# A change to a kernel

A Trainium2 kernel in raw Bass. Each change is traced through the code before it is run; then its result is given, and at the end why.

## The inputs

From the reference program:

~~~python
D_MODEL = 1024
BATCH = 1
SEQ = 512
DEPTH = 1
CTX_LEN = 256
GRID_W = 64
N_SUBLAYERS = 3
D_FF = 2816
FFN_HALF = 0.5
GLA_HEADS = 4
GLA_DK = 64
GLA_DV = 128
GLA_GATE_RANK = 16
GLA_GATE_NORMALIZER = 16.0
HGRN_HEADS = 4
HGRN_DK = 128
HGRN_DV = 128
GLA_QK = GLA_HEADS * GLA_DK
GLA_V = GLA_HEADS * GLA_DV
HGRN_K = HGRN_HEADS * HGRN_DK
HGRN_V = HGRN_HEADS * HGRN_DV
MIX_WIDTH = GLA_V + HGRN_V
IN_SPLITS = (GLA_QK, GLA_QK, GLA_V, GLA_V, GLA_GATE_RANK, GLA_GATE_RANK, HGRN_K, HGRN_K, HGRN_K, HGRN_V, HGRN_V)
IN_WIDTH = sum(IN_SPLITS)
CHUNK = 32
LN_EPS = 1e-5
NORM_EPS = 1e-6
POS_THETA = 10000.0
DN_ALPHA = (2.0 * DEPTH) ** 0.25
DN_BETA = (8.0 * DEPTH) ** -0.25
kernel_name = "hybrid_gla_hgrn2_dit_layer"
_drawn_inputs = setup_inputs
def setup_inputs(seed: int = 0) -> dict:
    key = jax.random.key(seed)
    ks = jax.random.split(key, 24)
    f32 = jnp.float32
    def w(k, shape, fan_in, scale=1.0):
        return jax.random.normal(k, shape, f32) * (scale * fan_in ** -0.5)
    def noise(k, shape, scale):
        return jax.random.normal(k, shape, f32) * scale
    n_mod = 3 * N_SUBLAYERS
    return {
        "x": jax.random.normal(ks[0], (BATCH, SEQ, D_MODEL), f32),
        "c": jax.random.normal(ks[1], (BATCH, D_MODEL), f32),
        "ctx": jax.random.normal(ks[2], (BATCH, CTX_LEN, D_MODEL), f32),
        "c_ctx": jax.random.normal(ks[3], (D_MODEL,), f32),
        "w_ada": w(ks[4], (DEPTH, D_MODEL, n_mod * D_MODEL), D_MODEL, 0.5),
        "b_ada": noise(ks[5], (DEPTH, n_mod * D_MODEL), 0.02),
        "ln_gain": 1.0 + noise(ks[6], (DEPTH, N_SUBLAYERS, D_MODEL), 0.05),
        "ln_bias": noise(ks[7], (DEPTH, N_SUBLAYERS, D_MODEL), 0.02),
        "ffn1_w_in": w(ks[8], (DEPTH, D_MODEL, 2 * D_FF), D_MODEL),
        "ffn1_w_out": w(ks[9], (DEPTH, D_FF, D_MODEL), D_FF, DN_BETA),
        "w_mix_in": w(ks[10], (DEPTH, D_MODEL, IN_WIDTH), D_MODEL),
        "gla_a2_fwd": w(ks[11], (DEPTH, GLA_GATE_RANK, GLA_QK), GLA_GATE_RANK),
        "gla_a2_bwd": w(ks[12], (DEPTH, GLA_GATE_RANK, GLA_QK), GLA_GATE_RANK),
        "gla_a_bias_fwd": noise(ks[13], (DEPTH, GLA_QK), 0.1),
        "gla_a_bias_bwd": noise(ks[14], (DEPTH, GLA_QK), 0.1),
        "hgrn_lb_logits": noise(ks[15], (2, DEPTH + 1, HGRN_K), 0.1),
        "gla_norm_gain": 1.0 + noise(ks[16], (DEPTH, GLA_DV), 0.05),
        "hgrn_norm_gain": 1.0 + noise(ks[17], (DEPTH, HGRN_DV), 0.05),
        "w_mix_out": w(ks[18], (DEPTH, MIX_WIDTH, D_MODEL), MIX_WIDTH, DN_BETA),
        "ffn2_w_in": w(ks[19], (DEPTH, D_MODEL, 2 * D_FF), D_MODEL),
        "ffn2_w_out": w(ks[20], (DEPTH, D_FF, D_MODEL), D_FF, DN_BETA),
    }
def setup_inputs(seed=0):
    import zlib
    import numpy as np
    out = dict(_drawn_inputs(seed))
    spreads = {}
    factors = {'ctx': 7.275,
     'c_ctx': 8.0,
     'b_ada': 5.222,
     'gla_a2_fwd': 3.587,
     'gla_a_bias_fwd': 8.0,
     'gla_a_bias_bwd': 8.0,
     'hgrn_lb_logits': 8.0,
     'gla_norm_gain': 8.0,
     'hgrn_norm_gain': 8.0}
    for name, (base, spread) in spreads.items():
        noise = np.random.default_rng([zlib.crc32(name.encode()), seed]).standard_normal(out[name].shape)
        drawn = base * np.exp(spread * noise) if base else spread * noise
        out[name] = jnp.asarray(drawn.astype(out[name].dtype))
    for name, factor in factors.items():
        out[name] = (out[name] * factor).astype(out[name].dtype)
    return out
~~~

## The kernel

This version passes the check below. Parts that the changes do not touch are left out, as marked.

~~~python
from contextlib import ExitStack
import concourse.bass as bass
from concourse import mybir
F32 = mybir.dt.float32
F32R = mybir.dt.float32r
I32 = mybir.dt.int32
ALU = mybir.AluOpType
ACT = mybir.ActivationFunctionType
P = 128
D = 1024
KT = D // P
FF = 2816
CTX, SEQ = 256, 512
TOK = CTX + SEQ
TT = TOK // 128
TC, TL = CTX // P, SEQ // P
CHUNK = 32
CPT = P // CHUNK
HALF = 64
NH = SEQ // HALF
W = 512
# ... lines 22 to 29 stand in the diff
GROUPS = [("G", 0), ("G", 1), ("H", 0), ("H", 1), ("H", 2), ("H", 3)]
FFN_PARTS = {"L1": (11, 11), "C": (22,), "L2": (11, 11)}
OUT_STEPS = {11: (3, 4, 4), 22: (4, 4, 4, 4, 3, 3)}
# ... lines 33 to 49 left out
    for g, (kind, _) in enumerate(GROUPS):
# ... lines 51 to 58 left out
def last_out_job(key):
    tag, part, half, _ = key
# ... lines 61 to 84 left out
PRE = counted([("ctx", 0, i) for i in range(TC)] + [("lat", 1, i) for i in range(TL)]
# ... lines 86 to 88 left out
STAT = counted([("pre", "lat", 0, i) for i in range(TL)] + [("pre", "ctx", 0, i) for i in range(TC)]
# ... lines 90 to 112 left out
def build(nc, t, out):
    with ExitStack() as ctx:
        def sb(name, shape, dt=F32, where=ctx):
            return where.enter_context(nc.sbuf_tensor(name, shape, dt))
        def sem(name):
            return ctx.enter_context(nc.semaphore(name))
# ... lines 119 to 121 left out
        xl = sb("xl", [P, TL, D])
        ident = sb("ident", [P, P])
        ones = sb("ones", [P, P])
        cols = sb("cols", [P, N_ROWS])
# ... lines 126 to 130 left out
        c_cols = sb("c_cols", [P, KT, CHUNK])
        quad_sum = sb("quad_sum", [P, 2])
        stats = sb("stats", [P, 12])
        last_stats = sb("last_stats", [P, TL, 12])
        mv = sb("mv", [P, TL + TC, 2])
        std = sb("std", [P, TL + TC])
        rstd = sb("rstd", [P, TL + TC])
        eps_ln = sb("eps_ln", [P, 1])
        eps_rms = sb("eps_rms", [P, 1])
        smask = sb("smask", [P, SEQ], mybir.dt.bfloat16)
        amask = sb("amask", [P, 2, P], I32)
        a2 = [sb(f"a2_{d}", [96, 256], F32R) for d in range(2)]
        dn = [sb(f"dn{d}", [P, NH]) for d in range(2)]
        fq = [sb(f"fq{d}", [P, NH]) for d in range(2)]
# ... lines 145 to 151 stand in the diff
            w_lo = [sb(f"w_lo{s}", [P, SLOT], F32R, s0) for s in range(2)]
            gain_bias_b = sb("gain_bias_b", [P, 2, D], F32, s0)
            gate_b = sb("gate_b", [P, D], F32, s0)
            xn = sb("xn", [P, D], F32, s0)
            hfull0 = sb("hfull", [P, KT, P], F32, s0)
            with ExitStack() as s3:
# ... lines 158 to 161 left out
                with ExitStack() as s1:
                    ada_slots = [ada_block] + [sb(f"ada_block{i}", [P, KT, 256], F32, s1) for i in range(1, 4)]
                    rows = sb("rows", [P, P], F32, s1)
                    prow = sb("prow", [8, W], F32, s1)
                    pcol = sb("pcol", [P, W], F32, s1)
                    tri = sb("tri", [P, 2, P], F32, s1)
                    xnT = sb("xnT", [P, KT, SEQ], F32, s1)
                with ExitStack() as s1:
                    hid_lat = [sb(f"hid_{x}_lat", [P, 11, W], F32R, s1) for x in ("hi", "lo")]
                with ExitStack() as s1:
                    hid_ctx = [sb(f"hid_{x}_ctx", [P, 22, CTX], F32R, s1) for x in ("hi", "lo")]
# ... lines 173 to 176 left out
                with ExitStack() as s1:
                    hid_last = [sb(f"hid_{x}_last", [P, 11, W], F32R, s1) for x in ("hi", "lo")]
# ... lines 179 to 183 left out
        for block in (xc, gain_bias_b):
            ada_slots.append(block[:, :, :].rearrange("p a (b c) -> p (a b) c", c=256))
        sums = small[:, 0:3 * (TL + TC)].rearrange("p (a b) -> p a b", b=3)
# ... lines 187 to 193 stand in the diff
                for s in range(2):
                    dst.append(sb(f"half_{kind}{s}", [P, SLOT // 2], dt, s2))
                    beside.append(sb(f"beside_{kind}{s}", [P, SLOT // 2], F32, s2))
            X0, L, K, EX = (b[:, 0:TOK] for b in beside[0:4])
            CS = [b[:, TOK:TOK + CTX] for b in beside[0:2]]
            B, C = (beside[4][:, i * SEQ:(i + 1) * SEQ] for i in range(2))
            Q = [beside[5][:, i * SEQ:(i + 1) * SEQ] for i in range(2)]
            def per_direction(d):
                return (sb(f"tail{d}", [P, TOK], F32, s2), sb(f"tail_u{d}", [P, 3 * P], F32, s2),
                        sb(f"kinv{d}", [P, SEQ], F32, s2), sb(f"qdec{d}", [P, SEQ], F32, s2),
                        sb(f"qstate{d}", [P, SEQ], F32, s2))
# ... lines 205 to 209 left out
            mT = sb("mT", [P, KT, SEQ], F32, s2)
            vtok = sb("vtok", [P, TT, D], F32, s2)
            set1 = per_direction(1)
            gates = [sb(f"gate{i}", [P, SEQ], F32, s2) for i in range(4)]
            lr = sb("lr", [96, TOK], F32R, s2)
            SQ = sb("squares", [P, SEQ], F32, s2)
        TAIL, TAILU, KINV, QDEC, QST = zip(set0, set1)
        TAILX = [TAIL[d][:, CTX:TOK] for d in range(2)]
        second_att = mT[:, 6, :].rearrange("p (a b) -> p a b", b=P)
        ps = ctx.enter_context(nc.psum_tensor("ps", [P, 8, W], F32))
# ... lines 220 to 226 stand in the diff
        def stat_col(what, i):
            return i if what == "lat" else TL + i
# ... lines 229 to 241 left out
        def ada_slot(m):
            return ada_slots[m % ADA_SLOTS if m < ADA_FIRST else 0]
# ... lines 244 to 247 left out
        def h_cols(q):
            what, _, i = list(PRE)[q]
# ... lines 250 to 288 left out
        def weights(i):
            narrow, s = JOBS[i][0] in ("mix", "early"), slot_of(i)
            raw, hi, lo = (v_raw, v_hi, v_lo) if narrow else (w_raw, w_hi, w_lo)
            if JOBS[i] == ("LR",):
                return (raw[i % 2][:, 0:KT * 32],) + tuple(x[s][:, 0:KT * 96] for x in (hi, lo))
            return tuple(x[:, 0:weight_size(i)] for x in (raw[i % 2], hi[s], lo[s]))
        def split_views(i):
            raw, hi, lo = weights(i)
            if JOBS[i] != ("LR",):
                return raw, hi, lo
            raw = raw.rearrange("p (k c) -> p k c", c=32).unsqueeze(2).to_broadcast([P, KT, 3, 32])
            return (raw,) + tuple(x.rearrange("p (k u c) -> p k u c", u=3, c=32) for x in (hi, lo))
# ... lines 301 to 303 left out
        s_czero = sem("c_columns_zeroed")
        s_quad = sem("quadrant_sum_ready")
        s_const = sem("constants_loaded")
        s_x = [sem(f"x{i}_loaded") for i in range(TL)]
        s_smask = sem("scan_mask_loaded")
        s_ctx = sem("context_loaded")
        s_pos = sem("position_columns_added")
# ... lines 311 to 317 stand in the diff
        s_xnT = sem("first_turned_tokens_taken")
        s_fada = sem("first_ada_products_done")
# ... lines 320 to 323 left out
        s_loaded = [sem(f"slot{s}_loaded") for s in range(2)]
        s_hi = [sem(f"slot{s}_hi_ready") for s in range(3)]
        s_lo = [sem(f"slot{s}_lo_ready") for s in range(3)]
        s_done = [sem(f"slot{s}_products_done") for s in range(3)]
        s_sum = sem("centred_squares_summed")
        s_ada_first = [sem(f"ada_slot{i}_loaded") for i in range(ADA_SLOTS)]
        s_ada_loaded = sem("ada_loaded")
        s_ada_done = sem("ada_products_done")
# ... lines 332 to 337 stand in the diff
        s_lbe = sem("lb_exp_ready")
        s_own = sem("vector_chain")
        s_scale = sem("scale_ready")
        s_stat = sem("stats_ready")
# ... lines 342 to 419 left out
        w1i = t["ffn1_w_in"].rearrange("(k p) n -> p k n", p=P)
# ... lines 421 to 425 left out
        wad = t["w_ada"].rearrange("(k p) n -> p k n", p=P)
# ... lines 427 to 439 left out
        def _(sp):
            def load(i):
                key, s = JOBS[i], i % 2
                raw = weights(i)[0]
                if i >= 2:
                    sp.wait_ge(s_lo[slot_of(i - 2)], USES[i - 2] + 1)
                if key[0] == "V" and key[1] == 0:
                    pass
                if key[1:2] == ("in",):
                    tag, _, part, j = key
                    c0 = (sum(FFN_PARTS[tag][:part]) + j) * P
                    src = w2i if tag == "L2" else w1i
# ... lines 452 to 459 stand in the diff
                    k0, kk = out_k(tag, part, step)
                    k0 += sum(FFN_PARTS[tag][:part])
                    src, c0, width = (w2o if tag == "L2" else w1o), half * W, W
                elif key[0] == "V":
                    src, k0, kk, c0, width = wmi, 4 * key[2], 4, (C_GV, C_RI)[key[1]], W
                elif key[0] == "LR":
                    src, k0, kk, c0, width = wmi, 0, KT, C_LR, 32
                elif key[0] == "mix":
                    src, k0, kk, c0, width = wmi, 0, KT, mix_column(key[1], key[2]), P
                elif key[0] == "early":
                    src, k0, kk, c0, width = wmo, 2 * key[1], 2, 0, W
                else:
                    src, k0, kk, c0, width = wmo, 4 * key[2], 4, key[1] * W, W
                dst = raw.rearrange("p (k c) -> p k c", c=width)
                mid = (kk + 1) // 2
                for a, b in ((0, mid), (mid, kk)):
                    sp.dma_start(dst[:, a:b, :], src[:, k0 + a:k0 + b, c0:c0 + width]).then_inc(s_loaded[s], 16)
            def gain_bias(s):
                for dst, name in ((gain_b, "ln_gain"), (bias_b, "ln_bias")):
                    sp.dma_start(dst[:, :], t[name][s:s + 1, :].broadcast_to([P, D])).then_inc(s_gb, 16)
            def tokens(i):
                sp.dma_start(xl[:, i, :], t["x"][i * P:(i + 1) * P, :]).then_inc(s_x[i], 16)
            tokens(0)
            sp.dma_start(pcol[:, :], t["k_pcol"]).then_inc(s_pcol, 16)
            tokens(1)
            for row, n, name in ((R_BADA, 72, "b_ada"), (R_LB, 16, "hgrn_lb_logits"), (R_GAIN, 1, "gla_norm_gain"),
                                 (R_GAIN + 1, 1, "hgrn_norm_gain")):
# ... lines 487 to 496 stand in the diff
                    sp.wait_ge(s_ex, n2(len(GROUPS) - 1, 1))
                load(i)
                if i == 3:
                    sp.wait_ge(s_fada, ADA_SLOTS)
                    for j in range(TC):
                        sp.dma_start(xc[:, j, :], t["ctx"][j * P:(j + 1) * P, :]).then_inc(s_ctx, 16)
                    sp.dma_start(smask[:, :], t["k_smask"][:, 0:SEQ]).then_inc(s_smask, 16)
                    gain_bias(0)
                if key == ("mo", 0, 1):
                    sp.wait_ge(s_o, ATT[len(GROUPS) - 1, 0, KT - 1] + 1)
                    gain_bias(1)
                if key == ("L2", "in", 0, 6):
                    sp.wait_ge(s_xnew, POST["lat", 1, TL - 1] + 1)
                    gain_bias(2)
            for i in range(TL):
                sp.wait_ge(s_xnew, POST["lat", 2, i] + 1)
                sp.dma_start(out[i * P:(i + 1) * P, :], xl[:, i, :]).then_inc(s_out, 16)
            sp.wait_ge(s_out, 16 * TL)
        @block.gpsimd
        def _(pool):
            def ada(m):
                if m > ADA_FIRST and for_latent_alone(m - 1):
# ... lines 519 to 529 stand in the diff
                nc.gpsimd.tensor_tensor(xl[:, i, W:D], xl[:, i, W:D], pcol[:, :], ALU.add).then_inc(s_pos, 1)
            nc.gpsimd.memset(c_cols[:, :, :], 0.0).then_inc(s_czero, 1)
# ... lines 532 to 547 stand in the diff
                ada(m)
            pool.wait_ge(s_h, PRE["ctx", 1, TC - 1] + 1)
            for d in range(2):
# ... lines 551 to 558 left out
            for ab in range(2):
                i = JOB["V", 1, ab]
                pool.wait_ge(s_lo[slot_of(i)], USES[i] + 1)
            nc.gpsimd.memset(CS[0][:, CTX - 1:CTX], 0.0).then_inc(s_attz, 1)
            nc.gpsimd.memset(CS[1][:, 0:1], 0.0).then_inc(s_attz, 1)
            def plus_one(g, name):
# ... lines 565 to 567 left out
                nc.gpsimd.tensor_scalar(buf, buf, BIG, 1.0, ALU.min, ALU.add).then_inc(s_sc, 1)
# ... lines 569 to 580 left out
            for g, (kind, _) in enumerate(GROUPS):
# ... lines 582 to 588 left out
                elif nxt == "H":
# ... lines 590 to 592 left out
                if g == 2:
                    pool.wait_ge(s_U, n2(1, 1))
                    nc.gpsimd.memset(vtok[:, 0, 0:SEQ], 0.0).then_inc(s_attz, 1)
        @block.scalar
        def _(act):
            def wait_done(i):
                act.wait_ge(s_done[slot_of(i)], USES[i] + 1)
            def split_hi(i):
                if i >= len(JOBS):
# ... lines 602 to 608 stand in the diff
                    act.wait_ge(s_tailu, n2(len(GROUPS) - 1, 1))
                nc.scalar.activation(hi, raw, ACT.Copy).then_inc(s_hi[s], 1)
            def std_of(what, stream, s, a, b):
                act.wait_ge(s_stat, STAT[what, stream, s, b - 1] + 1)
                c = stat_col(stream, 0)
                nc.scalar.activation(std[:, c + a:c + b], mv[:, c + a:c + b, 1], ACT.Sqrt, bias=eps_ln[:, :]
                                     ).then_inc(s_std, 1)
            def centred_std(what, stream, s, i):
                c, n = stat_col(stream, i), STAT[what, stream, s, i]
                act.wait_ge(s_stat, n + 1)
                nc.scalar.activation(between_sq[:, :], x_of(stream, i), ACT.Square, bias=mv[:, c, 0:1], scale=-1.0,
                                     accum_out=mv[:, c, 1:2]).then_inc(s_sum, 1)
                act.wait_ge(s_sum, n - STAT["post", "ctx", 0, 0] + 1)
                nc.scalar.activation(std[:, c:c + 1], mv[:, c, 1:2], ACT.Sqrt, bias=eps_ln[:, :], scale=1.0 / D
                                     ).then_inc(s_std, 1)
            def modulate(q, k0=0, k1=KT):
# ... lines 625 to 632 left out
                for k in range(k0, k1):
                    ins = nc.scalar.activation(h_full(q)[:, k, :], ps[:, turn_banks(q)[k // 4], (k % 4) * P:(k % 4 + 1) * P],
                                               ACT.Identity, bias=mods[:, (3 * s + 1) * KT + k, v:v + 1],
                                               scale=scale1[:, k, v:v + 1])
                if k1 == KT:
                    ins.then_inc(s_mod, 1)
            def high_part(q):
                act.wait_ge(s_mod, q + 1)
                nc.scalar.activation(h_hi[:, :, h_cols(q)], h_full(q), ACT.Copy).then_inc(s_hhi, 1)
            def gate_rows(n, tiles_before):
# ... lines 643 to 645 left out
                nc.scalar.activation(gate_b[:, :].rearrange("p (a b) -> p a b", b=W), ps[:, b:b + 2, :], ACT.Copy,
                                     scale=1.0 if n == 2 else 0.5).then_inc(s_gate, 1)
            def ffn(tag):
# ... lines 649 to 651 left out
                for part, tiles in enumerate(FFN_PARTS[tag]):
                    for j in range(tiles):
# ... lines 654 to 660 left out
                        nc.scalar.activation(hid_hi[:, j, :], glu[:, j % 2, 0:n], ACT.Copy).then_inc(s_hidhi, 1)
# ... lines 662 to 668 left out
            def between(tag, b):
# ... lines 670 to 677 left out
                if tag == "C":
# ... lines 679 to 681 left out
                    if b == 14:
                        std_of("pre", "lat", 1, 0, TL)
# ... lines 684 to 690 left out
                        nc.scalar.preload_act_table_set("sqrt_and_others")
                        gate_rows(1, Y["L1", 1, 1, TL - 1] + 1)
                if tag == "L2" and b == 8:
# ... lines 694 to 703 stand in the diff
                                 ).then_inc(s_silu_c, 1)
            nc.scalar.preload_act_table_set("sqrt_and_others")
            act.wait_ge(s_zero, 1)
            def take_turned(i):
                act.wait_ge(s_fturned, i + 1)
# ... lines 709 to 733 stand in the diff
            nc.scalar.activation(small[:, 16:32], small[:, 16:32], ACT.Exp).then_inc(s_lbe, 1)
            act.wait_ge(s_zero, 8)
# ... lines 736 to 739 left out
            for i in range(TC):
                centred_std("pre", "ctx", 1, i)
# ... lines 742 to 745 left out
            def v_tile(v, tile):
# ... lines 747 to 751 left out
                nc.scalar.activation(vtok[:, tile, v * W:(v + 1) * W], ps[:, bank, :], ACT.Copy).then_inc(s_vev, 1)
# ... lines 753 to 761 left out
            nc.scalar.activation(lr[:, 0:CTX], ps[0:96, 1, 0:CTX], ACT.Copy).then_inc(s_lrhi, 1)
# ... lines 763 to 765 left out
            def forget_exp(g, d):
# ... lines 767 to 770 left out
                nc.scalar.activation(X0[:, 0:CTX], ps[:, 1, 0:CTX], ACT.Exp, scale=-1.0).then_inc(s_e, 1)
            def forget_sigmoid(g, d):
# ... lines 773 to 775 left out
                nc.scalar.activation(X0, X0, ACT.Exp, scale=-1.0).then_inc(s_sig, 1)
# ... lines 777 to 780 left out
            def gla_abs(g, d):
                act.wait_ge(s_z, Z[g, d] + 1)
                act.wait_ge(s_ld, n2(g, d) - 1)
                bias = cols[:, R_GBIAS + 2 * d + g:R_GBIAS + 2 * d + g + 1]
                nc.scalar.activation(X0[:, CTX:TOK], ps[:, 0, :], ACT.Abs, bias=bias)
                nc.scalar.activation(X0[:, 0:CTX], ps[:, 1, 0:CTX], ACT.Abs, bias=bias).then_inc(s_abs, 1)
            def gla_log(g, d):
                act.wait_ge(s_abs, Z[g, d] + 1)
                nc.scalar.activation(X0, X0, ACT.Exp, scale=-1.0).then_inc(s_ez, 1)
                act.wait_ge(s_ez, Z[g, d] + 1)
                nc.scalar.activation(X0, X0, ACT.Ln, bias=1.0).then_inc(s_lz, 1)
            def decays(g, d):
# ... lines 793 to 796 left out
                nc.scalar.activation(QDEC[d][:, :], C, ACT.Exp, scale=sc).then_inc(s_eq, 1)
                nc.scalar.activation(KINV[d][:, :], C, ACT.Exp, scale=-sc).then_inc(s_ei, 1)
                act.wait_ge(s_df, n2(g, d))
                nc.scalar.activation(EX[:, 0:CTX], CS[d], ACT.Exp, scale=sc)
                nc.scalar.activation(EX[:, CTX:TOK], EX[:, CTX:TOK], ACT.Exp, scale=sc).then_inc(s_ex, 1)
# ... lines 802 to 804 left out
                nc.scalar.activation(em[d][:, :], B[:, mid:mid + 1], ACT.Exp, scale=sc).then_inc(s_fac, 1)
# ... lines 806 to 817 left out
            def inverse_rms(g):
                for hd, _, _ in heads_of(g):
                    act.wait_ge(s_ms, hd + 1)
                    nc.scalar.activation(squares_of(hd), ps[:, ms_bank(g, hd), :], ACT.Ln, bias=eps_rms[:, :],
                                         scale=1.0 / P).then_inc(s_lnms, 1)
# ... lines 823 to 957 left out
        def _(dve):
# ... lines 959 to 965 left out
            def split_lo(i):
                if i >= len(JOBS):
                    return
                s, n = slot_of(i), USES[i]
                raw, hi, lo = split_views(i)
                dve.wait_ge(s_hi[s], n + 1)
                if waits_for_tails(i):
                    dve.wait_ge(s_tailu, n2(len(GROUPS) - 1, 1))
                nc.vector.tensor_tensor(lo, raw, hi.bitcast(F32), ALU.subtract).then_inc(s_lo[s], 1)
# ... lines 975 to 989 left out
            def ada_out(m):
                dve.wait_ge(s_ada_turned, m + 1 - ADA_FIRST)
                b, n = ADA_SEQ[m], 1 if for_latent_alone(m) else 2
                bias = cols[:, 2 * b:2 * b + 2].unsqueeze(2).to_broadcast([P, 2, n])
# ... lines 994 to 1075 left out
            def ffn(tag, gate):
# ... lines 1077 to 1080 left out
                for part, tiles in enumerate(FFN_PARTS[tag]):
                    for j in range(tiles):
# ... lines 1083 to 1092 left out
                        nc.vector.tensor_tensor(hf, ps[:, hidden_bank(tag, part, j) + 1, 0:n], hf, ALU.mult).then_inc(s_hf, 1)
# ... lines 1094 to 1115 left out
                                        post_center("lat", 2, tile)
                                        post_scale("lat", 2, tile)
# ... lines 1118 to 1127 left out
            def between(tag, b):
# ... lines 1129 to 1140 left out
                if tag == "C":
# ... lines 1142 to 1149 left out
                    if b in (11, 12):
                        statistics("pre", "lat", 1, b - 11)
                    if b in (12, 13):
                        statistics("pre", "lat", 1, b - 10)
                    if b == 13:
                        scale_of(1)
                    if b in (17, 19, 21, 23):
# ... lines 1157 to 1188 stand in the diff
                                        ALU.add).then_inc(s_scale, 1)
            def first_low(k):
# ... lines 1191 to 1214 stand in the diff
            ex = small[:, 16:32].rearrange("p (d l h) -> p d l h", d=2, l=2)
            dve.wait_ge(s_cols, 1)
            link(nc.vector.tensor_tensor(lb[:, :, :], lg[:, :, 0, :], lg[:, :, 1, :], ALU.max))
            nc.vector.tensor_tensor(ex[:, :, 0, :], lg[:, :, 0, :], lb[:, :, :], ALU.subtract)
            nc.vector.tensor_tensor(ex[:, :, 1, :], lg[:, :, 1, :], lb[:, :, :], ALU.subtract).then_inc(s_lbd, 1)
            dve.wait_ge(s_ones, 16)
            for d in range(2):
                src, dst = (ident[:, :], tri[:, d, :]) if d == 0 else (ident[:, ::-1], tri[:, d, ::-1])
                ins = nc.vector.tensor_tensor_scan(dst, ones[:, :], src, 0.0, ALU.mult, ALU.add)
# ... lines 1224 to 1226 left out
            link(nc.vector.tensor_tensor(lb1[:, :, :], ex[:, :, 0, :], ex[:, :, 1, :], ALU.add))
            link(nc.vector.reciprocal(lb1[:, :, :], lb1[:, :, :]))
            link(nc.vector.tensor_tensor(lb[:, :, :], ex[:, :, 0, :], lb1[:, :, :], ALU.mult))
            link(nc.vector.tensor_scalar(lb1[:, :, :], lb[:, :, :], -1.0, 1.0, ALU.mult, ALU.add))
# ... lines 1231 to 1238 left out
            for v in range(2):
                for ab in range(2):
                    split_lo(JOB["V", v, ab] + 2)
                if v == 0:
# ... lines 1243 to 1246 left out
                    for d in range(2):
                        nc.vector.tensor_tensor(a2[d][32:64, :], SQ[32:64, d * 256:(d + 1) * 256],
                                                a2[d][32:64, :].bitcast(F32), ALU.subtract).then_inc(s_a2split, 1)
# ... lines 1250 to 1254 left out
            def forget_plus_one(g, d):
                dve.wait_ge(s_e, FG[g, d] + 1)
                nc.vector.tensor_scalar(X0, X0, BIG, 1.0, ALU.min, ALU.add).then_inc(s_e1, 1)
            def forget(g, d):
                n = GROUPS[g][1]
                dve.wait_ge(s_sig, FG[g, d] + 1)
                nc.vector.tensor_scalar(X0, X0, lb1[:, d, n:n + 1], lb[:, d, n:n + 1], ALU.mult, ALU.add).then_inc(s_f, 1)
                dve.wait_ge(s_f, FG[g, d] + 1)
                dve.wait_ge(s_tail, n2(g, d) - 1)
                nc.vector.tensor_scalar(K, X0, -1.0, 1.0, ALU.mult, ALU.add).then_inc(s_kf, 1)
            def gla_min(g, d):
                dve.wait_ge(s_abs, Z[g, d] + 1)
                dve.wait_ge(s_tail, n2(g, d) - 1)
                bias = cols[:, R_GBIAS + 2 * d + g:R_GBIAS + 2 * d + g + 1]
                nc.vector.tensor_scalar(EX[:, CTX:TOK], ps[:, 0, :], bias, 0.0, ALU.add, ALU.min)
                nc.vector.tensor_scalar(EX[:, 0:CTX], ps[:, 1, 0:CTX], bias, 0.0, ALU.add, ALU.min).then_inc(s_zm, 1)
            def gla_log_decay(g, d):
# ... lines 1272 to 1274 left out
                nc.vector.tensor_tensor(L, EX, X0, ALU.subtract).then_inc(s_ld, 1)
            def scans(g, d):
# ... lines 1277 to 1285 left out
                src, dst = (L[:, 1:CTX][:, ::-1], CS[0][:, 0:CTX - 1][:, ::-1]) if d == 0 else (L[:, 0:CTX - 1], CS[1][:, 1:CTX])
# ... lines 1287 to 1502 left out
        def _(pe):
# ... lines 1504 to 1507 left out
            def ready(i):
                pe.wait_ge(s_lo[slot_of(i)], USES[i] + 1)
            def project(i, width, c, m, cells, k0=0, k1=KT):
                hi, lo = (x.rearrange("p (k c) -> p k c", c=width) for x in weights(i)[1:])
# ... lines 1512 to 1516 left out
            def ada(m):
                if for_latent_alone(m):
                    return
                pe.wait_ge(s_ada_loaded, 16 * (m - ADA_FIRST + 1))
                if m > ADA_FIRST:
                    pe.wait_ge(s_ada_out, m - ADA_FIRST)
                else:
                    pe.wait_ge(s_frow, ADA_FIRST)
                for k in range(KT):
                    q0 = (k % CPT) * CHUNK
                    ins = nc.tensor.matmul(ada_row_ps[q0:q0 + CHUNK, :], c_cols[:, k, :], ada_slot(m)[:, k, :],
                                           start=k < CPT, stop=k >= KT - CPT)
                ins.then_inc(s_ada_done, 1)
# ... lines 1530 to 1579 left out
            def out_half(tag, part, half, b):
# ... lines 1581 to 1585 left out
                for s in range(steps):
                    i = JOB[tag, "out", part, half, s]
                    k0, kk = out_k(tag, part, s)
                    hi, lo = (x.rearrange("p (k c) -> p k c", c=W) for x in weights(i)[1:])
# ... lines 1590 to 1620 left out
            def last_half():
# ... lines 1622 to 1626 left out
                for s, tile in LAST_ORDER:
                    i = JOB["L2", "out", part, half, s]
                    k0, kk = out_k("L2", part, s)
                    hi, lo = (x.rearrange("p (k c) -> p k c", c=W) for x in weights(i)[1:])
# ... lines 1631 to 1671 left out
            def first_ada(m):
                pe.wait_ge(s_ada_first[m % ADA_SLOTS], 16 * (m // ADA_SLOTS + 1))
                if m >= 2:
                    pe.wait_ge(s_frow, m - 1)
                for k in range(KT):
                    q0 = (k % CPT) * CHUNK
                    ins = nc.tensor.matmul(first_row_ps[m % 2][q0:q0 + CHUNK, :], c_cols[:, k, :], ada_slot(m)[:, k, :],
# ... lines 1679 to 1692 stand in the diff
                pe.wait_ge(s_fxn, i + 1)
                if i >= 2:
                    pe.wait_ge(s_xnT, i - 1)
                for k in range(KT):
                    ins = nc.tensor.transpose(ps[:, FIRST_TURN[i % 2] + k // 4, (k % 4) * P:(k % 4 + 1) * P],
                                              first_xn[i % 2][:, k * P:(k + 1) * P], ident[:, :])
# ... lines 1699 to 1742 stand in the diff
            pe.wait_ge(s_h, PRE["ctx", 0, TC - 1] + 1)
            ffn("C")
            for v in range(2):
                a_b = [JOB["V", v, ab] for ab in range(2)]
                for tiles in (range(TC, TT), range(TC)):
                    for ab, i in enumerate(a_b):
                        hi, lo = (x.rearrange("p (k c) -> p k c", c=W) for x in weights(i)[1:])
                        ready(i)
# ... lines 1751 to 1818 left out
            def turn_tails(g, d):
# ... lines 1820 to 1827 left out
                for j in range(5):
# ... lines 1829 to 1833 left out
                    dst = ps[:, 4, j * P:(j + 1) * P] if j < 4 else ps[:, 5, 0:P]
                    ins = nc.tensor.transpose(dst, src, ident[:, :])
                ins.then_inc(s_T, 1)
            def attention(g, d, hd):
                _, p0, pn = heads_of(g)[[h[0] for h in heads_of(g)].index(hd)]
# ... lines 1839 to 1851 left out
                for c in range(0, SEQ, P):
                    ins = nc.tensor.matmul(ps[a0:a0 + HALF, bank, c + b0:c + b0 + HALF], TAILX[d][rows_h, c + a0:c + a0 + HALF],
                                           QDEC[d][rows_h, c + b0:c + b0 + HALF], start=True, stop=True,
                                           skip_group_check=True)
                ins.then_inc(s_att, 1)
            def attention_pair(g, d):
# ... lines 1858 to 1868 left out
                for c in range(0, SEQ, P):
                    for hd, p0, pn in heads_of(g):
                        ins = nc.tensor.matmul(ps[a0:a0 + HALF, att_bank(g, hd), c + b0:c + b0 + HALF],
                                               TAILX[d][p0:p0 + pn, c + a0:c + a0 + HALF],
                                               QDEC[d][p0:p0 + pn, c + b0:c + b0 + HALF], start=True, stop=True,
                                               skip_group_check=True)
# ... lines 1875 to 1886 left out
            def readout_states(g, d):
# ... lines 1888 to 1892 left out
                for tile in range(TL):
                    c = slice(tile * P, (tile + 1) * P)
                    for hd, p0, pn in heads_of(g):
                        ins = nc.tensor.matmul(ps[:, o_bank(g, hd), c], St[p0:p0 + pn, order(d).index(tile), :],
                                               QST[d][p0:p0 + pn, c], start=d == 0 and tile == 0, stop=d == 1,
                                               skip_group_check=True)
# ... lines 1899 to 1975 left out
            def merged_product(key, tiles):
                i = JOB[key]
                half, k0, n = (0, 2 * key[1], 2) if key[0] == "early" else (key[1], 4 * key[2], 4)
                hi, lo = (x.rearrange("p (k c) -> p k c", c=W) for x in weights(i)[1:])
# ... lines 1980 to 2045 left out
    prow, pcol = position_rows()
# ... lines 2047 to 2076 left out
~~~

## The check

Each version is built for the chip and then run in the instruction-level simulator with its race detector on. The run must end, and the outputs must be finite and agree with the reference within bounds. A version can fail by a data race, a semaphore race, a deadlock, NaN or inf, wrong values, a read of memory that it has not written, or a refusal by the build. The simulator fills memory that was never written with NaN and refuses most reads of bytes that still belong to an earlier tile.

## Change 1, to the kernel above

~~~diff
--- before.py
+++ after.py
@@ -22,8 +22,8 @@
 ALPHA = 2.0 ** 0.25
 C_GQ, C_GK, C_GV, C_GG, C_LR = 0, 256, 512, 1024, 1536
 C_RQ, C_RFF, C_RFB, C_RI, C_RG = 1568, 2080, 2592, 3104, 3616
-R_BADA, R_GBIAS, R_LB, R_GAIN, R_C = 0, 72, 76, 92, 94
-N_ROWS = 110
+R_BADA, R_GBIAS, R_LB, R_GAIN, R_C = 0, 72, 76, 92, 96
+N_CONST, N_ROWS = 94, 112
 SLOT = 8 * 256
 ADA_FIRST, ADA_BLOCKS, ADA_SLOTS = 8, 36, 6
 ADA_SEQ = [0, 4, 1, 5, 2, 6, 3, 7] + list(range(8, ADA_BLOCKS))
@@ -145,7 +145,7 @@
         fu = [sb(f"fu{d}", [P, NH]) for d in range(2)]
         em = [sb(f"em{d}", [P, 1]) for d in range(2)]
         dec = [sb(f"dec{d}", [P, TL]) for d in range(2)]
-        sb("w_offset", [P, 120])
+        sb("w_offset", [P, 118])
         with ExitStack() as s0:
             w_raw = [sb(f"w_raw{s}", [P, SLOT], F32, s0) for s in range(2)]
             w_hi = [sb(f"w_hi{s}", [P, SLOT], F32R, s0) for s in range(2)]
@@ -187,7 +187,6 @@
         mod_k = hfull0[:, :, :].rearrange("p (a b) c -> p a (b c)", a=2)
         first_row = glu[:, 0, :]
         first_xn = xn[:, :], hfull0[:, :, :].rearrange("p a b -> p (a b)")
-        spread = gate_b[0:8, 0:SEQ]
         with ExitStack() as s2:
             v_raw, v_hi, v_lo, beside = [], [], [], []
             for kind, (dst, dt) in (("raw", (v_raw, F32)), ("hi", (v_hi, F32R)), ("lo", (v_lo, F32R))):
@@ -220,7 +219,7 @@
         ada_row_ps = ps[:, 7, 0:256]
         ada_ps = ps[:, 7, 256:260].rearrange("p (a b) -> p a b", b=2)
         first_row_ps = [ps[:, b, 0:256] for b in (7, 4)]
-        first_ada_ps = ps[:, 5, 0:8].rearrange("p (u a b) -> p u a b", u=2, b=2)
+        first_ada_ps = [ps[:, b, 0:8].rearrange("p (u a b) -> p u a b", u=2, b=2) for b in (3, 5, 5, 5)]
         cols_ps = ps[:, 4, 256:256 + N_ROWS]
         def x_of(what, i):
             return xl[:, i, :] if what == "lat" else xc[:, i, :]
@@ -311,7 +310,12 @@
         s_prow = sem("identity_and_position_rows_loaded")
         s_pcol = sem("position_columns_loaded")
         s_ones = sem("ones_loaded")
-        s_spread = sem("row_spreader_ready")
+        s_crow = sem("conditions_loaded")
+        s_ccols = sem("condition_columns_ready")
+        s_w = sem("first_weight_pieces_loaded")
+        s_whi = [sem(f"first_weights{j}_hi_pieces_ready") for j in range(2)]
+        s_wlo = [sem(f"first_weights{j}_lo_pieces_ready") for j in range(2)]
+        s_nb = sem("first_scales_and_offsets_ready")
         s_posps = sem("position_rows_spread")
         s_fxn = sem("first_tokens_normalized")
         s_fturned = sem("first_tokens_turned")
@@ -332,6 +336,7 @@
         s_ada_out = sem("ada_evacuated")
         s_ada_row = sem("ada_rows_or_sums_taken")
         s_ada_turned = sem("ada_rows_turned")
+        s_ccols_ps = sem("condition_columns_turned")
         s_cols_ps = sem("cols_turned")
         s_cols = sem("cols_ready")
         s_silu_c = sem("silu_c_ready")
@@ -452,8 +457,6 @@
                     dst = raw.rearrange("p (k u c) -> p k u c", u=2, c=P)
                     for u in range(2):
                         sp.dma_start(dst[:, :, u, :], src[:, :, u * FF + c0:u * FF + c0 + P]).then_inc(s_loaded[s], 16)
-                        if (i, u) == (1, 0):
-                            sp.dma_start(ones[:, :], t["k_ones"]).then_inc(s_ones, 16)
                     return
                 if key[1:2] == ("out",):
                     tag, _, part, half, step = key
@@ -487,10 +490,18 @@
                 sp.dma_start(rows[row:row + n, :], t[name]).then_inc(s_const, 16)
             for i in range(2, TL):
                 tokens(i)
-            load(0)
-            load(1)
-            for m in range(ADA_SLOTS):
-                sp.wait_ge(s_ada_first[m], 32 if m + ADA_SLOTS < ADA_FIRST else 16)
+            for pair in range(4):
+                for m in (2 * pair, 2 * pair + 1):
+                    if m >= ADA_SLOTS:
+                        sp.wait_ge(s_fada, m + 1 - ADA_SLOTS)
+                    b = ADA_SEQ[m]
+                    sp.dma_start(ada_slot(m)[:, :, :], wad[:, :, b * 256:(b + 1) * 256]).then_inc(s_ada_first[m % ADA_SLOTS], 16)
+                for j in range(2):
+                    dst = weights(j)[0].rearrange("p (k u c) -> p k u c", u=2, c=P)
+                    for u in range(2):
+                        sp.dma_start(dst[:, 2 * pair:2 * pair + 2, u, :],
+                                     w1i[:, 2 * pair:2 * pair + 2, u * FF + j * P:u * FF + (j + 1) * P]).then_inc(s_w, 16)
+            sp.dma_start(ones[:, :], t["k_ones"]).then_inc(s_ones, 16)
             for i in range(2, len(JOBS)):
                 key = JOBS[i]
                 if waits_for_tails(i):
@@ -519,11 +530,11 @@
                     pool.wait_ge(s_ada_row, m - ADA_FIRST)
                 elif m > ADA_FIRST:
                     pool.wait_ge(s_ada_done, m - ADA_FIRST)
-                elif m >= ADA_SLOTS:
-                    pool.wait_ge(s_fada, m + 1 - ADA_SLOTS if m < ADA_FIRST else ADA_FIRST)
+                else:
+                    pool.wait_ge(s_fada, ADA_FIRST)
                 b = ADA_SEQ[m]
                 pool.dma_start(ada_slot(m)[:, :, :], wad[:, :, b * 256:(b + 1) * 256]
-                               ).then_inc(s_ada_first[m % ADA_SLOTS] if m < ADA_FIRST else s_ada_loaded, 16)
+                               ).then_inc(s_ada_loaded, 16)
             def positions(i):
                 pool.wait_ge(s_x[i], 16)
                 pool.wait_ge(s_pcol, 16)
@@ -532,16 +543,11 @@
             nc.gpsimd.memset(eps_ln[:, :], 1e-5).then_inc(s_zero, 1)
             for i in range(TL):
                 positions(i)
-            pool.wait_ge(s_ones, 16)
-            for m in range(ADA_SLOTS):
-                ada(m)
             nc.gpsimd.memset(eps_rms[:, :], 1e-6).then_inc(s_zero, 1)
             for d in range(2):
                 nc.gpsimd.memset(fq[d][:, :], 1.0).then_inc(s_zero, 1)
                 nc.gpsimd.memset(fu[d][:, :], 1.0).then_inc(s_zero, 1)
                 nc.gpsimd.memset(dn[d][:, :], 0.0).then_inc(s_zero, 1)
-            for m in range(ADA_SLOTS, ADA_FIRST):
-                ada(m)
             pool.wait_ge(s_smask, 16)
             nc.gpsimd.memset(smask[:, CHUNK::HALF], 1.0).then_inc(s_zero, 1)
             for m in range(ADA_FIRST, ADA_BLOCKS):
@@ -602,7 +608,7 @@
                     return
                 s, n = slot_of(i), USES[i]
                 raw, hi, _ = split_views(i)
-                act.wait_ge(s_loaded[i % 2], 32 * (i // 2) + 32)
+                act.wait_ge(s_loaded[i % 2], 32 * (i // 2))
                 if n:
                     act.wait_ge(s_done[s], n)
                 if waits_for_tails(i):
@@ -694,10 +700,11 @@
                     gate_rows(3, Y["M", 0, 1, 3] + 1)
             act.dma_start(prow[:, :], t["k_prow"]).then_inc(s_prow, 16)
             act.dma_start(ident[:, :], t["k_ident"]).then_inc(s_prow, 16)
-            for row, n, name in ((R_C, 8, "c"), (R_C + 8, 8, "c_ctx"), (R_GBIAS, 2, "gla_a_bias_fwd"),
-                                 (R_GBIAS + 2, 2, "gla_a_bias_bwd")):
+            for row, n, name in ((R_C, 8, "c"), (R_C + 8, 8, "c_ctx")):
+                act.dma_start(rows[row:row + n, :], t[name]).then_inc(s_crow, 16)
+            for row, n, name in ((R_GBIAS, 2, "gla_a_bias_fwd"), (R_GBIAS + 2, 2, "gla_a_bias_bwd")):
                 act.dma_start(rows[row:row + n, :], t[name]).then_inc(s_const, 16)
-            act.wait_ge(s_cols, 1)
+            act.wait_ge(s_ccols, 1)
             act.wait_ge(s_czero, 1)
             nc.scalar.activation(c_cols[:, :, 0:2].rearrange("p k v -> p v k"),
                                  cols[:, R_C:R_C + 16].rearrange("p (v k) -> p v k", v=2), ACT.Silu
@@ -709,25 +716,42 @@
                 b = FIRST_TURN[i % 2]
                 nc.scalar.activation(xnT[:, :, i * P:(i + 1) * P], ps[:, b:b + 2, :].rearrange("p a (b c) -> p (a b) c", c=P),
                                      ACT.Copy).then_inc(s_xnT, 1)
+            def first_normalize(i):
+                act.wait_ge(s_nb, i + 1)
+                if i >= 2:
+                    act.wait_ge(s_fturned, i - 1)
+                nc.scalar.activation(first_xn[i % 2], xl[:, i, :], ACT.Identity, bias=std[:, i:i + 1], scale=rstd[:, i:i + 1]
+                                     ).then_inc(s_fxn, 1)
+            def first_weights_hi(j, pair):
+                raw, hi, _ = weights(j)
+                c = slice(512 * pair, 512 * (pair + 1))
+                act.wait_ge(s_w, 64 * (pair + 1))
+                nc.scalar.activation(hi[:, c], raw[:, c], ACT.Copy).then_inc(s_whi[j] if pair < 3 else s_hi[j], 1)
             std_of("pre", "lat", 0, 0, 1)
+            first_normalize(0)
             std_of("pre", "lat", 0, 1, 2)
-            split_hi(0)
+            first_normalize(1)
             take_turned(0)
             std_of("pre", "lat", 0, 2, 3)
-            split_hi(1)
+            first_normalize(2)
             take_turned(1)
             std_of("pre", "lat", 0, 3, 4)
+            first_normalize(3)
+            first_weights_hi(0, 0)
             take_turned(2)
+            first_weights_hi(1, 0)
             take_turned(3)
             act.wait_ge(s_xnT, TL)
             for pair in range(4):
+                if pair:
+                    first_weights_hi(0, pair)
+                    first_weights_hi(1, pair)
                 act.wait_ge(s_scale, pair + 1)
                 for k in (2 * pair, 2 * pair + 1):
                     if k >= 2:
                         act.wait_ge(s_hk, k - 1)
                     nc.scalar.activation(mod_k[:, k % 2, :], xnT[:, k, :], ACT.Identity, bias=mods[:, KT + k, 0:1],
                                          scale=scale1[:, k, 0:1]).then_inc(s_fmod, 1)
-                for k in (2 * pair, 2 * pair + 1):
                     act.wait_ge(s_fmod, k + 1)
                     nc.scalar.activation(h_hi[:, k, 0:SEQ], mod_k[:, k % 2, :], ACT.Copy).then_inc(s_fhi, 1)
             act.wait_ge(s_lbd, 1)
@@ -1157,32 +1181,35 @@
                         low_part(PRE["lat", 1, (b - 17) // 2])
                     if b in (16, 18, 20):
                         normalize("lat", 1, (b - 14) // 2)
-            dve.wait_ge(s_prow, 32)
-            nc.vector.tensor_copy(spread.rearrange("p (a b) -> p a b", b=64),
-                                  ident[0:8, 0:8].unsqueeze(2).to_broadcast([8, 8, 64])).then_inc(s_spread, 1)
-            def first_statistics(i):
+            def first_add(i):
                 dve.wait_ge(s_x[i], 16)
                 dve.wait_ge(s_posps, i + 1)
                 link(nc.vector.tensor_tensor(xl[:, i, 0:W], ps[:, i, :], xl[:, i, 0:W], ALU.add))
+            def first_statistics(i):
                 dve.wait_ge(s_pos, i + 1)
                 statistics("pre", "lat", 0, i)
-            def first_normalize(i):
+            def first_scale(i):
                 reciprocal_std("pre", "lat", 0, i)
-                if i >= 2:
-                    dve.wait_ge(s_fturned, i - 1)
-                nc.vector.tensor_scalar(first_xn[i % 2], xl[:, i, :], mv[:, i, 0:1], rstd[:, i:i + 1], ALU.subtract, ALU.mult
-                                        ).then_inc(s_fxn, 1)
-            def first_modulation(pair):
+                nc.vector.tensor_scalar(std[:, i:i + 1], mv[:, i, 0:1], rstd[:, i:i + 1], -1.0, ALU.mult, ALU.mult
+                                        ).then_inc(s_nb, 1)
+            def first_weights_lo(j, pair):
+                raw, hi, lo = weights(j)
+                c = slice(512 * pair, 512 * (pair + 1))
+                dve.wait_ge(s_whi[j] if pair < 3 else s_hi[j], pair + 1 if pair < 3 else 1)
+                nc.vector.tensor_tensor(lo[:, c], raw[:, c], hi[:, c].bitcast(F32), ALU.subtract
+                                        ).then_inc(s_wlo[j] if pair < 3 else s_lo[j], 1)
+            def first_rows(pair):
                 for m in (2 * pair, 2 * pair + 1):
                     dve.wait_ge(s_fada, m + 1)
                     if pair:
                         dve.wait_ge(s_fpair, pair)
                     nc.vector.tensor_copy(first_row[:, (m % 2) * 256:(m % 2 + 1) * 256], first_row_ps[m % 2]
                                           ).then_inc(s_frow, 1)
+            def first_modulation(pair):
                 dve.wait_ge(s_fpair, pair + 1)
                 dst = mods[:, 0:16, :].rearrange("p (u b j) v -> p u b j v", u=2, b=4)[:, :, pair, :, :]
                 bias = cols[:, 0:16].rearrange("p (u b j) -> p u b j", u=2, b=4)[:, :, pair, :]
-                nc.vector.tensor_tensor(dst, first_ada_ps, bias.unsqueeze(3).to_broadcast([P, 2, 2, 2]), ALU.add
+                nc.vector.tensor_tensor(dst, first_ada_ps[pair], bias.unsqueeze(3).to_broadcast([P, 2, 2, 2]), ALU.add
                                         ).then_inc(s_fout, 1)
                 dve.wait_ge(s_fout, pair + 1)
                 nc.vector.tensor_scalar(scale1[:, 2 * pair:2 * pair + 2, :], mods[:, 2 * pair:2 * pair + 2, :], 1.0, None,
@@ -1191,24 +1218,28 @@
                 dve.wait_ge(s_fhi, k + 1)
                 nc.vector.tensor_tensor(h_lo[:, k, 0:SEQ], mod_k[:, k % 2, :], h_hi[:, k, 0:SEQ].bitcast(F32), ALU.subtract
                                         ).then_inc(s_hk, 1)
-            first_statistics(0)
-            dve.wait_ge(s_cols_ps, 1)
-            nc.vector.tensor_copy(cols[:, :], cols_ps).then_inc(s_cols, 1)
-            first_statistics(1)
-            first_normalize(0)
-            for i in range(2, TL):
-                first_statistics(i)
-                first_normalize(i - 1)
-            first_normalize(TL - 1)
+            dve.wait_ge(s_prow, 32)
             link(nc.vector.tensor_tensor(quad_sum[:, :], ident[:, 0:2], ident[:, CHUNK:CHUNK + 2], ALU.add))
             link(nc.vector.tensor_tensor(quad_sum[:, :], quad_sum[:, :], ident[:, 2 * CHUNK:2 * CHUNK + 2], ALU.add))
             nc.vector.tensor_tensor(quad_sum[:, :], quad_sum[:, :], ident[:, 3 * CHUNK:3 * CHUNK + 2],
                                     ALU.add).then_inc(s_quad, 1)
-            split_lo(0)
+            first_add(0)
+            dve.wait_ge(s_ccols_ps, 1)
+            nc.vector.tensor_copy(cols[:, R_C:N_ROWS], cols_ps[:, R_C:N_ROWS]).then_inc(s_ccols, 1)
+            first_statistics(0)
+            for i in range(1, TL):
+                first_add(i)
+                first_scale(i - 1)
+                first_statistics(i)
+            dve.wait_ge(s_cols_ps, 1)
+            nc.vector.tensor_copy(cols[:, 0:N_CONST], cols_ps[:, 0:N_CONST]).then_inc(s_cols, 1)
+            first_scale(TL - 1)
             for pair in range(4):
+                first_rows(pair)
+                first_weights_lo(0, pair)
+                first_weights_lo(1, pair)
+                dve.wait_ge(s_cols, 1)
                 first_modulation(pair)
-                if pair == 0:
-                    split_lo(1)
                 first_low(2 * pair)
                 first_low(2 * pair + 1)
             lg = cols[:, R_LB:R_LB + 16].rearrange("p (d l h) -> p d l h", d=2, l=2)
@@ -1679,14 +1710,16 @@
                                            start=k < CPT, stop=k >= KT - CPT)
                 ins.then_inc(s_fada, 1)
             def first_pair_turn(pair):
+                pe.wait_ge(s_quad, 1)
                 pe.wait_ge(s_frow, 2 * pair + 2)
-                pe.wait_ge(s_xnT, TL)
+                pe.wait_ge(s_stat, STAT["pre", "lat", 0, TL - 1] + 1)
                 if pair:
+                    pe.wait_ge(s_xnT, TL)
                     pe.wait_ge(s_fout, pair)
                 for u in range(2):
                     for j in range(2):
                         c = 256 * u + j * P
-                        ins = nc.tensor.matmul(first_ada_ps[:, u, j, :], first_row[:, c:c + P], quad_sum[:, :],
+                        ins = nc.tensor.matmul(first_ada_ps[pair][:, u, j, :], first_row[:, c:c + P], quad_sum[:, :],
                                                start=True, stop=True)
                 ins.then_inc(s_fpair, 1)
             def first_turn(i):
@@ -1699,44 +1732,52 @@
                 ins.then_inc(s_fturned, 1)
             def first_products(j, *ks):
                 i = JOB["L1", "in", 0, j]
-                ready(i)
                 for k in ks:
+                    if k < 6:
+                        pe.wait_ge(s_wlo[j], k // 2 + 1)
+                    else:
+                        ready(i)
                     pe.wait_ge(s_hk, k + 1)
                     for u in range(2):
                         ins = project(i, 256, u * P, P, [(2 * j + u, 0, SEQ, 0)], k, k + 1)
                 if ks[-1] == KT - 1:
                     ins.then_inc(s_done[slot_of(i)], 1)
-            def spread_rows(i):
-                nc.tensor.matmul(ps[:, i, :], spread[:, i * P:(i + 1) * P], prow[:, :], start=True, stop=True
-                                 ).then_inc(s_posps, 1)
+            def position_rows_of(i):
+                for r in range(2):
+                    ins = nc.tensor.matmul(ps[HALF * r:HALF * (r + 1), i, :], ident[0:8, 2 * i + r:2 * i + r + 1].to_broadcast([8, HALF]),
+                                           prow[:, :], start=True, stop=True, skip_group_check=True)
+                ins.then_inc(s_posps, 1)
+            pe.wait_ge(s_czero, 1)
+            for _ in range(5):
+                nc.tensor.matmul(first_row_ps[0], c_cols[:, 0:4, :].rearrange("p a b -> p (a b)"),
+                                 c_cols[:, :, :].rearrange("p a b -> p (a b)"), start=True, stop=True)
             pe.wait_ge(s_prow, 32)
-            pe.wait_ge(s_spread, 1)
-            spread_rows(0)
-            spread_rows(1)
-            pe.wait_ge(s_const, 16 * 8)
-            nc.tensor.transpose(cols_ps, rows[0:N_ROWS, :], ident[0:N_ROWS, 0:N_ROWS]).then_inc(s_cols_ps, 1)
-            spread_rows(2)
-            spread_rows(3)
-            for i in range(TL):
-                first_turn(i)
+            position_rows_of(0)
+            pe.wait_ge(s_crow, 32)
+            nc.tensor.transpose(cols_ps[:, R_C:N_ROWS], rows[R_C:N_ROWS, :], ident[R_C:N_ROWS, R_C:N_ROWS]
+                                ).then_inc(s_ccols_ps, 1)
+            for i in range(1, TL):
+                position_rows_of(i)
+            pe.wait_ge(s_const, 16 * 6)
+            nc.tensor.transpose(cols_ps[:, 0:N_CONST], rows[0:N_CONST, :], ident[0:N_CONST, 0:N_CONST]).then_inc(s_cols_ps, 1)
+            first_turn(0)
             pe.wait_ge(s_silu_c, 1)
             first_ada(0)
+            first_turn(1)
             first_ada(1)
-            pe.wait_ge(s_quad, 1)
+            first_turn(2)
             first_pair_turn(0)
-            for pair in range(2):
+            first_turn(3)
+            for pair in range(3):
+                first_products(0, 2 * pair)
                 first_ada(2 * pair + 2)
                 first_ada(2 * pair + 3)
-                first_products(0, 2 * pair)
+                first_products(0, 2 * pair + 1)
                 first_pair_turn(pair + 1)
-                first_products(0, 2 * pair + 1)
-                first_products(1, 2 * pair, 2 * pair + 1)
-            first_ada(6)
-            first_ada(7)
-            first_products(0, 4)
-            first_pair_turn(3)
-            first_products(0, 5)
-            first_products(1, 4)
+                if pair < 2:
+                    first_products(1, 2 * pair, 2 * pair + 1)
+                else:
+                    first_products(1, 4)
             first_products(0, 6, 7)
             first_products(1, 5, 6, 7)
             ffn("L1")
~~~

### Trace

1. The diff, hunk by hunk.
- `R_C` 94→96, `N_CONST` 94, `N_ROWS` 112: shapes of `cols`, `cols_ps`, row slices.
- `w_offset` 120→118 columns.
- `spread` in `gate_b` goes.
- `first_ada_ps` becomes four views: bank 3, then bank 5 three times.
- New `s_crow`, `s_ccols`, `s_w`, `s_whi`, `s_wlo`, `s_nb`, `s_ccols_ps`; `s_spread` goes.
- SP: `ones` load moves; `load(0)`, `load(1)` become eight pieces per pair on `s_ada_first` and `s_w`.
- Pool: first eight ada loads and the `s_ones` wait go.
- ACT: `split_hi` threshold 32*(i//2); condition DMAs on `s_crow`; silu waits `s_ccols`; normalization and first weight splits move in.
- DVE: `first_add`, `first_scale`, `first_weights_lo`, `first_rows`; two `cols` copies.
- PE: zero-operand warm-up, two `cols` transposes, position rows by broadcast, interleaved turns and ada products.

2. Space. `cols` grows by two fp32 columns and `w_offset` shrinks by two; the following addresses stay put. `cols[:, 94:96]` is never written; the printed readers take 0:16, `R_GBIAS` 72–75, `R_LB` 76–91 and `R_C` 96–111, none of them in the gap.

3. Constant counts. On `s_const`: four row loads on SP and two on ACT, six in all, 96, and PE waits `16 * 6`. On `s_crow`: two, and PE waits 32. Both are totals, so no mix of increments can satisfy them early. The row transposes read 96:112 and 0:94, all loaded, with `ident` of matching partitions; partition 96 is a legal tile start.

4. Warm-up. `c_cols` is zeroed before `pe.wait_ge(s_czero, 1)`; the product is 128×256 into bank 7. ACT later overwrites `c_cols[:, :, 0:2]`. Is that ordered? ACT waits `s_ccols`, which follows `s_ccols_ps`, an increment on a PE transpose issued after the warm-up. The Trainium skill's tensor-engine page has matmuls complete in program order, so those reads are over.

5. Position rows. `ident[0:8, 2*i+r]` broadcast to 64 columns selects row 2i+r of `prow`, for partitions 64r onward of bank i. `s_posps` reaches i+1 after the second half. The numbers equal the old spread.

6. Normalization. DVE writes `std[:, i]` = -mean·rstd and increments `s_nb`; ACT computes x·rstd + that after `s_nb` ≥ i+1. The form is right. `reciprocal_std` is unseen.

7. Bank 3 for pair 0. Position tile 3 sits there until `first_add(3)`. PE waits for the last "pre lat 0" statistic, which DVE issues after that linked add. Later `first_products(1, 0, 1)` takes bank 3, but its `s_hk` depends on `s_scale`, which follows `first_modulation(0)` reading bank 3. Closed, subject to `FIRST_TURN`, whose definition is left out.

8. Deadlock by hand. DVE: add 0, condition copy, stats 0, add 1, scale 0, stats 1, and so on. ACT `first_normalize(2)` needs `s_fturned` 1, from PE `first_turn(0)`, needing `s_fxn` 1. PE `first_ada(0)` needs silu, which is earlier on ACT. SP's pair 3 waits `s_fada` 1 and 2; blocks 0 and 1 were issued in pair 0. PE `first_pair_turn(0)` needs `s_frow` 2, which DVE gives after scale 3, needing no later PE work. `first_products(0, 0)` needs `s_wlo` 1 and `s_hk` 1, neither dependent on `first_ada(2)`. No cycle appears.

9. `s_loaded`. Jobs 0 and 1 no longer use it, so job 2 waits 32*1 and job 3 32*1; the first loads on each parity provide 32. Later loads wait for `s_lo` of job i-2, so the previous fill has been consumed before the next is issued. Consistent.

10. Now `s_w`. SP issues, for each pair, four DMAs, each `.then_inc(s_w, 16)`, on one semaphore. Pairs 0, 1 and 2 use m = 0..5, so `if m >= ADA_SLOTS` never holds and nothing is waited for between them; the first wait is at m=6. So 12 weight DMAs, up to 192 counts, can be in flight. ACT does `act.wait_ge(s_w, 64 * (pair + 1))`, with pair 0 at 64. Must those 64 come from pair 0? Nothing says so. The Trainium skill's DMA page says each DMA contributes through up to 16 engines that finish independently, completion is not FIFO per issuing queue, and two DMAs in flight on one semaphore can satisfy the earlier wait before its data landed.

11. Could some other wait order them? ACT reaches `first_weights_hi(0, 0)` after `first_normalize(3)`, which depends on tokens, constants and `s_fturned` 2. `s_fturned` 2 follows `first_ada(0)`, which waits `s_ada_first[0]` for block 0 only: a different DMA and semaphore. Neither proves that pair 0's weight pieces landed. Pair 1 at 128 has the same hole against pair 2, all three sets being issued together. Only the last total, 256, is unambiguous. The neighbours keep one semaphore per in-flight load, as in `s_x[i]` and `s_ada_first[m % ADA_SLOTS]`. Here the count is ambiguous, and `raw` may be read while a piece is still being written.

12. Bank 4, continuing. The constants' transpose writes `cols_ps[:, 0:N_CONST]` there while DVE may still read `cols_ps[:, R_C:N_ROWS]`; PE waits only `s_const`. Then `first_ada(1)` writes bank 4, columns 0:256, behind `s_fxn` 2, whereas the second `cols` copy follows `first_statistics(3)` on DVE. No wait on `s_cols` precedes it on PE. The columns are disjoint, but the PSUM page of the Trainium skill counts a same-bank access by two engines as a collision. In time, tokens and constants come ahead of ada block 1 on SP, so an actual overlap is less likely than the missing order suggests.

13. Remaining places. `xc` and `gain_bias_b` serve as ada slots 4 and 5 and are refilled after `s_fada` ≥ 6, so m=4 and 5 are consumed. Pool's `ada(8)` waits `s_fada` 8. `s_zero` still totals 8 before `smask`. These hold.

14. Weighing. The values computed are right if the loads land in order. The certain fault by program structure is the partial-count wait on `s_w`, which increments of different DMAs in flight can meet; it holds on every schedule. The bank 4 pairs are second, since they share no bytes and need overlap or a bank-granular check. The forecast is a semaphore race at ACT's first `s_w` wait.

Verdict before the run: it fails with a semaphore race (chance of passing: 10 in 100).

### Result

The version failed with a data race.

~~~text
PsumBankConflict: PSUM bank conflict (core 0): DVE READ(ps) and the earlier PE WRITE(ps) both use PSUM bank 4, partitions 0-31, and nothing orders them: the earlier instruction is PE instruction #15 and engine DVE is only synchronized with PE instructions through #8.
Prior Instruction I-4592 :  PE Matmult wait:S[constants_loaded]>=96 out=[dt.float32@ps_set+2304:[[4096, 128], [1, 94]]] in=[dt.float32@ident_set:[[128, 94], [1, 94]], dt.float32@rows_set:[[128, 94], [1, 128]]] start_tensor_calc=True stop_tensor_calc=True is_transpose=True tile_size=(128, 128) tile_position=(0, 0)  update:S[cols_turned]++1
Current Instruction I-2265 : DVE TensorCopy wait:S[condition_columns_turned]>=1 out=[dt.float32@cols_set+96:[[112, 128], [1, 16]]] in=[dt.float32@ps_set+2400:[[4096, 128], [1, 16]]]  update:S[condition_columns_ready]++1
~~~

## Trying a fix

Step 12: PE's instruction #15, the constants' transpose, writes bank 4 while DVE's condition copy reads it, DVE being synchronized only through #8. PE needs `s_ccols` there and `s_cols` before `first_ada(1)`. Step 10's shared `s_w` needs one semaphore per pair.

~~~diff
--- before.py
+++ after.py
@@ -313,5 +313,5 @@
         s_crow = sem("conditions_loaded")
         s_ccols = sem("condition_columns_ready")
-        s_w = sem("first_weight_pieces_loaded")
+        s_w = [sem(f"first_weight_pieces{i}_loaded") for i in range(4)]
         s_whi = [sem(f"first_weights{j}_hi_pieces_ready") for j in range(2)]
         s_wlo = [sem(f"first_weights{j}_lo_pieces_ready") for j in range(2)]
@@ -501,5 +501,5 @@
                     for u in range(2):
                         sp.dma_start(dst[:, 2 * pair:2 * pair + 2, u, :],
-                                     w1i[:, 2 * pair:2 * pair + 2, u * FF + j * P:u * FF + (j + 1) * P]).then_inc(s_w, 16)
+                                     w1i[:, 2 * pair:2 * pair + 2, u * FF + j * P:u * FF + (j + 1) * P]).then_inc(s_w[pair], 16)
             sp.dma_start(ones[:, :], t["k_ones"]).then_inc(s_ones, 16)
             for i in range(2, len(JOBS)):
@@ -726,5 +726,5 @@
                 raw, hi, _ = weights(j)
                 c = slice(512 * pair, 512 * (pair + 1))
-                act.wait_ge(s_w, 64 * (pair + 1))
+                act.wait_ge(s_w[pair], 64)
                 nc.scalar.activation(hi[:, c], raw[:, c], ACT.Copy).then_inc(s_whi[j] if pair < 3 else s_hi[j], 1)
             std_of("pre", "lat", 0, 0, 1)
@@ -1760,4 +1760,5 @@
                 position_rows_of(i)
             pe.wait_ge(s_const, 16 * 6)
+            pe.wait_ge(s_ccols, 1)
             nc.tensor.transpose(cols_ps[:, 0:N_CONST], rows[0:N_CONST, :], ident[0:N_CONST, 0:N_CONST]).then_inc(s_cols_ps, 1)
             first_turn(0)
@@ -1765,4 +1766,5 @@
             first_ada(0)
             first_turn(1)
+            pe.wait_ge(s_cols, 1)
             first_ada(1)
             first_turn(2)
~~~

Both bank 4 copies now finish before PE writes the bank again. The condition copy needs only position tile 0; the constants' copy needs `first_scale(2)`, which likely needs no turn beyond `first_turn(0)`, so no cycle appears. Each `s_w[pair]` receives exactly four increments of 16, so 64 is a full total. Three more semaphores and the left-out `FIRST_TURN` banks are the remaining risks, both small beside the faults closed. Chance of passing: 80 in 100.

The patched version passed the check.

The pass confirms the bank 4 waits. It does not test the `s_w` hunk alone, which follows from the count, and the patched version was not run on a chip. The patch cures the fault; the price is that `first_ada(1)` now waits until DVE has done the addition and the statistics of the last token tile and the constants' copy. "needs only position tile 0" is false: the copy also waits for `s_x[0]`, `s_prow` and `s_ccols_ps`. That the constants' copy needs no later turn guessed at the left-out `reciprocal_std`.

## Why change 1 failed

The deciding rule is in the message and in the Trainium skill's PSUM page: two engines on one bank and quadrant must be ordered, whatever the columns. In the old kernel one transpose and one copy existed, and `pe.wait_ge(s_silu_c, 1)` protected the later `first_ada(1)`, because silu waited `s_cols`.

By that page an overlap on a chip raises `PSUM_COLLISION` and can spoil data.

The trace in hindsight. Step 12 quoted the right pair and the missing wait, then played it down: "an actual overlap is less likely than the missing order suggests". That timing argument concerned `first_ada(1)`, not the constants' transpose, and the rule asks for order rather than likelihood. Step 14 then ranked `s_w` first as holding "on every schedule", putting the bank 4 pairs second because they "need overlap or a bank-granular check"; the check is bank-granular.

The printed code settles the ranking. ACT executes `act.wait_ge(s_ccols, 1)` before any `first_weights_hi`, and `s_ccols` comes from the very DVE copy in the conflict; it also executes `take_turned(0)` first, whose `s_fturned` comes from `first_turn(0)`, which PE issues after the constants' transpose. So the unordered bank access is always met before the first `s_w` wait, and it too is unordered on every schedule.

The `s_w` hole that steps 10 and 11 describe is real: the next pair's increments are ordered neither after the wait nor after the increments it counted. No run reported it; the patched version does not have it, since each pair has its own semaphore. Step 1 miscounted SP's loads as "eight pieces per pair": the loop issues six DMAs per pair, two on `s_ada_first` and four on `s_w`, and step 10 has the four right. Step 2's list of the printed readers leaves out `ada_out`, whose `cols[:, 2 * b:2 * b + 2]` reaches column 71 at most, so the gap stays unread there too.

To carry over. Where two engines access the same quadrant of one PSUM bank, check that a wait orders them, even if the columns are disjoint. Splitting one transpose and its evacuation into two adds such a pair: the second TensorE write and the first VectorE copy. Rank two unordered accesses by which stands first in the waits, not by how likely they are to overlap.
